# A change to a kernel

A Trainium2 kernel in Tile. Each change is traced through the code before it is run; then its result is given, and at the end why.

## The inputs

From the reference program:

~~~python
D_MODEL = 1024
BATCH = 1
SEQ = 1024
DEPTH = 1
DEC_BATCH = 8
DEC_SEQ = 1
PAST_LEN = 4096
PAGE_SIZE = 128
GLA_HEADS = 4
GLA_DK = 64
GLA_DV = 128
GLA_GATE_RANK = 16
GLA_GATE_NORM = 16.0
GLA_CHUNK = 64
MLA_HEADS = 4
MLA_NOPE = 128
MLA_ROPE = 64
MLA_V = 128
MLA_Q_RANK = 256
MLA_KV_RANK = 128
ROPE_THETA = 10000.0
Q_BLOCK = 128
MLA_SCALE = 1.0 / math.sqrt(MLA_NOPE + MLA_ROPE)
D_FF = 2816
EPS = 1e-6
GLA_WIDTH = GLA_HEADS * GLA_DV
MLA_WIDTH = MLA_HEADS * MLA_V
MIX_WIDTH = GLA_WIDTH + MLA_WIDTH
IN_SPLITS = (GLA_HEADS * GLA_DK, GLA_HEADS * GLA_DK, GLA_WIDTH, GLA_WIDTH, GLA_GATE_RANK,
             MLA_Q_RANK, MLA_KV_RANK, MLA_ROPE)
IN_WIDTH = sum(IN_SPLITS)
kernel_name = "hymba_gla_mla_macaron_step"
_first_inputs = setup_inputs
_narrow_inputs = setup_inputs
~~~

The reference program's inputs, by name, type and shape:

~~~text
x_prompt: float32 [1, 1024, 1024]
x_sample: float32 [8, 1, 1024]
cache_kv: float32 [1, 320, 128, 128]
cache_pe: float32 [1, 320, 128, 64]
state_gla: float32 [1, 8, 4, 64, 128]
page_table: int32 [8, 32]
ffn1_norm_w: float32 [1, 1024]
ffn1_w_gate: float32 [1, 1024, 2816]
ffn1_w_up: float32 [1, 1024, 2816]
ffn1_w_down: float32 [1, 2816, 1024]
mix_norm_w: float32 [1, 1024]
w_in: float32 [1, 1024, 2000]
gla_w_a_up: float32 [1, 16, 256]
gla_b_a: float32 [1, 256]
gla_norm_w: float32 [1, 128]
mla_q_norm_w: float32 [1, 256]
mla_w_uq: float32 [1, 256, 768]
mla_kv_norm_w: float32 [1, 128]
mla_w_uk: float32 [1, 128, 4, 128]
mla_w_uv: float32 [1, 128, 4, 128]
w_out: float32 [1, 1024, 1024]
ffn2_norm_w: float32 [1, 1024]
ffn2_w_gate: float32 [1, 1024, 2816]
ffn2_w_up: float32 [1, 1024, 2816]
ffn2_w_down: float32 [1, 2816, 1024]
final_norm_w: float32 [1024]
~~~

## The kernel

This version passes the check below. Parts that the changes do not touch are left out, as marked.

~~~python
import math
from contextlib import ExitStack
import numpy as np
import concourse.bass as bass
import concourse.tile as tile
from concourse import mybir
from concourse._compat import with_exitstack
F32 = mybir.dt.float32
F32R = mybir.dt.float32r
BF = mybir.dt.bfloat16
I32 = mybir.dt.int32
U8 = mybir.dt.uint8
AF = mybir.ActivationFunctionType
OP = mybir.AluOpType
AX = mybir.AxisListType
PSUM = bass.MemoryType.PSUM
DRAM = bass.MemoryType.DRAM
P = 128
D = 1024
KD = D // P
SEQ = 1024
NS = 8
T = SEQ + NS
BL = 260
# ... lines 25 to 27 left out
NP = FF // P // 2
# ... lines 29 to 31 left out
PAST = 4096
NPOOL = 320
NEG = -1.0e30
COL_Q, COL_K, COL_V, COL_G, COL_A, COL_CQ, COL_CKV, COL_KPE = 0, 256, 512, 1024, 1536, 1552, 1808, 1936
# ... lines 36 to 63 left out
def hybrid_step(ctx: ExitStack, tc: tile.TileContext, I, O, C):
    nc = tc.nc
    V, S, PE, GP = nc.vector, nc.scalar, nc.tensor, nc.gpsimd
    ld = nc.sync
    def pool(name, bufs=1, **kw):
# ... lines 69 to 74 left out
    def split(out_h, out_l, src, eng=V):
        S.activation(out_h, src, AF.Copy)
        eng.tensor_sub(out_l, src, out_h)
    def mm3(ps, pairs):
        n = 3 * len(pairs)
        i = 0
        for wh, wl, xh, xl in pairs:
            for w_, x_ in ((wh, xh), (wh, xl), (wl, xh)):
                PE.matmul(ps, w_, x_, start=i == 0, stop=i == n - 1)
                i += 1
    const = ctx.enter_context(tc.tile_pool(name="const", bufs=1))
    dram = ctx.enter_context(tc.tile_pool(name="dram", bufs=1, space=DRAM))
    ident = const.tile([P, P], F32, name="ident")
# ... lines 88 to 103 left out
    def sumsq(acc, sqp, src, m, n, eng=None):
# ... lines 105 to 111 left out
        ps = rbank()
# ... lines 113 to 120 left out
    def spread_all(R, r, sqp, L, scale=1.0):
# ... lines 122 to 128 left out
    def rstd(R, acc, sqp, s, inv_n, scale=1.0):
# ... lines 130 to 133 left out
    def spread(r, sqp, ps, n, scale=1.0):
# ... lines 135 to 139 left out
        raw = rawp.tile([P, KD, P], F32, name="raw", tag="raw")
# ... lines 141 to 145 left out
    N = [(cs.stop - cs.start) // 2 for cs in CH]
# ... lines 147 to 157 left out
                h, l = [pl.tile([P, 4, n], F32R, name=f"b{z}{i}", bufs=1) for z in "hl"]
# ... lines 159 to 178 left out
    def left_blocks(w, p, plain=False):
        raw = []
        for j in range(2):
            t = rawp.tile([P, 4, 2 * P], F32, name="raw", tag="raw")
# ... lines 183 to 195 left out
        s1, s2, s4 = [cr.tile([P, 4, P], F32, name="sl", tag="sl", bufs=3) for _ in range(3)]
# ... lines 197 to 212 left out
                p = pab.tile([P, 512], F32, name="pp", tag="pp")[:, :n]
# ... lines 214 to 234 left out
                p = pab.tile([P, 512], F32, name="pp", tag="pp")[:, :n]
# ... lines 236 to 238 left out
    def first_steps(wg, wu, B, k0, loaded, between=None):
# ... lines 240 to 250 left out
    KG = [list(range(k, min(k + 2, NP))) for k in range(0, NP, 2)]
    NT = N[0] + N[1]
# ... lines 253 to 263 left out
    def gate_up(wg, wu, B, k0, start, loaded):
        steps = [(p, (0, 1)) for p in range(k0, NP)] + [(p, (1,)) for p in range(k0)]
# ... lines 266 to 290 left out
    def down(Q, order, U, x, each, last_split):
# ... lines 292 to 295 left out
        def make(b, g):
            _, place, how = plan[b]
# ... lines 298 to 300 left out
        def load(b, g):
            i, place, _ = plan[b]
# ... lines 303 to 306 left out
            raw = rawp.tile([P, 2, NT], F32, name="traw", tag="raw")[:, :k]
# ... lines 308 to 316 left out
        steps = [(b, g) for b in range(7) for g in order]
        ahead = load(*steps[0])
        for n, (b, g) in enumerate(steps):
            i = plan[b][0]
            th, tl, ah, al = ahead
            if g == order[0]:
                c0b = [pab.tile([P, 512], F32, name="pp", tag="pp") for _ in range(2)]
                c1b = [pab.tile([P, 512], F32, name="pp", tag="pp") for _ in range(4)]
                bank = [[c0b[m // 2][:, m % 2 * 256:m % 2 * 256 + 256] for m in range(4)], [t[:, :N[1]] for t in c1b]]
# ... lines 326 to 329 left out
            for m in range(4):
                ms = slice(m * P, m * P + P)
                for kk in range(len(KG[g])):
                    first, last = g == order[0] and kk == 0, g == order[-1] and kk == len(KG[g]) - 1
# ... lines 334 to 369 left out
    rw_cm, rawp = pool("raw", 4, side="right")
# ... lines 371 to 377 left out
    tiles = [(t * P, P, I["x_prompt"][0, t * P:(t + 1) * P, :]) for t in range(8)] + [(SEQ, NS, I["x_sample"][:, 0, :])]
    xin = [xp.tile([P, D], F32, name=f"xin{i}", bufs=1) for i in range(9)]
    def fetch_x(i, t):
        n, src = tiles[i][1:]
# ... lines 382 to 403 left out
    def natural(c, q, ts):
        dgs = [token_factor(i, c) for i in ts]
        for hf in range(2):
            for i, dg in zip(ts, dgs):
# ... lines 408 to 416 left out
                for h in range(2):
                    a, e = max(o, h * N[c]), min(o + n, (h + 1) * N[c])
                    if a < e:
                        w_ = nw1[:, 4 * hf:4 * hf + 4].rearrange("p (m o) -> p m o", o=1).to_broadcast([P, 4, e - a])
# ... lines 421 to 446 left out
    def order(k0):
# ... lines 448 to 508 left out
        S.activation(hi, x, AF.Copy, scale=nwm[:, m:m + 1])
# ... lines 510 to 532 left out
        for _ in range(2 if b < 6 else 8):
# ... lines 534 to 558 left out
    for t_ in (qpp, qlp):
        GP.memset(t_, 0.0)
# ... lines 561 to 566 left out
    bb = gp.tile([P, 2, T], F32, name="bb")
    vn = gp.tile([P, 8, 512], F32, name="vn")
    psX_cm, psx = pool("psX", 1, space=PSUM)
    ps_cm, ps = pool("psA", 3, space=PSUM)
    psG_cm, psg = pool("psG", 2, space=PSUM)
    def bank(name="ps"):
        return ps.tile([P, 512], F32, name=name, tag="ps")
    rbank = bank
# ... lines 575 to 579 left out
    def win_weights(src):
        with tc.high_priority(offset=AHEAD):
            return (*wtile(src), src.shape[1])
    def win_tile(src, evict, wt=None, blocks=BLKS3):
        if wt is None:
            wt = win_weights(src)
        h, l, n = wt
        for s in blocks:
            p = mbank()[:, :s.stop - s.start]
            xh, xl = xparts(s)
            mm3(p[:n], [(h[:, k, :n], l[:, k, :n], xh[:, k], xl[:, k]) for k in range(KD)])
            with tc.high_priority(offset=AHEAD):
# ... lines 592 to 600 left out
    wt = [win_weights(w_in[:, c:c + P]) for c in (COL_CKV, COL_CQ)]
    for blocks in (BLKS[:2], BLKS[2:]):
# ... lines 603 to 605 left out
        for w_, ev in zip(wt, (ev_ckv, ev_cq(0))):
            win_tile(None, ev, w_, blocks)
    win_tile(w_in[:, COL_CQ + P:COL_CQ + 2 * P], ev_cq(1), blocks=BLKS)
    raw = rawp.tile([P, KD, P], F32, name="raw", tag="raw")
    ld.dma_start(raw[:, :, :64], w_in[:, COL_KPE:COL_KPE + 64].rearrange("(k p) f -> p k f", p=P))
    ld.dma_start(raw[:, :, 64:80], w_in[:, COL_A:COL_A + 16].rearrange("(k p) f -> p k f", p=P))
    wh = wp.tile([P, KD, P], F32R, name="wh", tag="wh")
    wl = wp.tile([P, KD, P], F32R, name="wl", tag="wl")
    with tc.high_priority(offset=AHEAD):
        split(wh[:, :, :80], wl[:, :, :80], raw[:, :, :80])
# ... lines 616 to 622 left out
    def ev_ka(p, s):
        n = s.stop - s.start
        V.tensor_mul(kraw[:, s], p[:64], R[:64, s])
        al = pr.tile([P, BL], F32, name="al", tag="al", bufs=1)
        V.tensor_mul(al[64:80, :n], p[64:80], R[64:80, s])
        for t in range(2):
            z = bank()
            PE.matmul(z[:, :n], wau[64:80, t * P:(t + 1) * P], al[64:80, :n], start=True, stop=True)
            a_ = le[:, t, s]
            V.tensor_scalar(a_, z[:, :n], ba[:, t:t + 1], None, op0=OP.add)
            V.tensor_scalar(bb[:, t, s], a_, 0.0, None, op0=OP.min)
            V.scalar_tensor_tensor(a_, bb[:, t, s], 2.0, a_, op0=OP.mult, op1=OP.subtract)
    win_tile(None, ev_ka, (wh, wl, 80), BLKS)
    S.activation(le, le, AF.Exp)
    S.activation(le, le, AF.Ln, bias=1.0)
    V.tensor_sub(bb, bb, le)
    for t in range(2):
        for c in range(8):
            cs = slice(c * P, (c + 1) * P)
            V.tensor_tensor_scan(bb[:, t, cs], ones, bb[:, t, cs], 0.0, op0=OP.mult, op1=OP.add)
    def store_tokens(src, w, s0, n, dst, keep=None):
        p = bank()
        PE.transpose(p[:n, :w], src[:w, s0:s0 + n], ident[:w, :w])
        o = keep if keep is not None else pr.tile([P, P], F32, name="o_", tag="o_")
        V.tensor_copy(o[:n, :w], p[:n, :w])
# ... lines 648 to 655 stand in the diff
        sw = pool_.tile([P, W], F32, name="sw", tag="sw", bufs=1)[:, :L]
        for r in range(0, n, 64):
            S.activation(sw[r:r + 32], src[r + 32:r + 64], AF.Copy)
            S.activation(sw[r + 32:r + 64], src[r:r + 32], AF.Copy)
        V.tensor_mul(sw[:n], sw[:n], sin)
        V.tensor_mul(dst, src, cos)
        V.tensor_add(dst, dst, sw[:n])
    lat = ckv
    kp = pr.tile([64, T], F32, name="kp", tag="kp", bufs=1)
    for s in BLKS:
        n = s.stop - s.start
        acc = pr.tile([P, BL], F32, name="acc", tag="acc")
        sumsq(acc, pr, ckv[:, s], 0, n)
        Rk = pr.tile([P, BL], F32, name="Rk", tag="Rk")
        rstd(Rk[:, :n], acc, pr, s, 1.0 / 128)
        acc = pr.tile([P, BL], F32, name="acc", tag="acc")
        for m in range(2):
            sumsq(acc, pr, cq[:, m, s], m, n)
        Rq = pr.tile([P, BL], F32, name="Rk", tag="Rk")
        rstd(Rq[:, :n], acc, pr, s, 1.0 / 256, scale=MLA_SCALE)
        V.scalar_tensor_tensor(lat[:, s], ckv[:, s], kvw[:, :1], Rk[:, :n], op0=OP.mult, op1=OP.mult)
        for m in range(2):
            V.scalar_tensor_tensor(cq[:, m, s], cq[:, m, s], qw[:, m:m + 1], Rq[:, :n], op0=OP.mult, op1=OP.mult)
    for s in BLKS:
        rope(pr, "ropew", kp[:, s], kraw[:, s], 64, s)
    latd = dram.tile([P, SEQ], F32, name="latd")
    kpd = dram.tile([64, SEQ], F32, name="kpd")
    ld.dma_start(latd, lat[:, :SEQ])
    qnd = dram.tile([P, 2, SEQ], F32, name="qnd")
    ld.dma_start(qnd, cq[:, :, :SEQ])
    ld.dma_start(kpd, kp[:, :SEQ])
    V.tensor_copy(lat_s, lat[:, SEQ:])
    V.tensor_copy(kp_s, kp[:64, SEQ:])
# ... lines 689 to 691 left out
    store_tokens(lat, P, SEQ, NS, O["new_kv_sample"][0, :, 0, :], keep=latn_s)
    store_tokens(kp, 64, SEQ, NS, O["new_pe_sample"][0, :, 0, :])
    w_uq, w_uk, w_uv = I["mla_w_uq"][0], I["mla_w_uk"][0], I["mla_w_uv"][0]
    wq = pr.tile([P, 2, 6, P], F32, name="wq", bufs=1)
    for k in range(2):
        src = w_uq[k * P:(k + 1) * P].rearrange("p (h d) -> p h d", h=4)
# ... lines 698 to 700 left out
    ld.dma_start(uk, w_uk)
    ss = slice(SEQ, T)
    qs_n = pr.tile([P, 6, NS], F32, name="qs_n", bufs=1)
    qrs = pr.tile([P, 2, NS], F32, name="qrs", bufs=1)
    p = bank().rearrange("p (h x) -> p h x", h=8)
# ... lines 706 to 709 left out
    for t in range(2):
        rope(pr, "ropew", qrs[:, t], qs_n[:, 4 + t], P, ss)
        for hh in range(2):
            a = slice(64 * hh, 64 * hh + 64)
            V.tensor_copy(qpp[:64, :, 2 * t + hh], qrs[a, t])
    for h in range(4):
        p = bank()
        PE.transpose(p[:, :P], uk[:, h], ident)
# ... lines 718 to 721 left out
    for t in range(2):
        win_tile(w_in[:, COL_Q + t * P:COL_Q + (t + 1) * P],
                 lambda p, s, t=t: V.scalar_tensor_tensor(q2[:, t, s], p, 0.125, R[:, s], op0=OP.mult, op1=OP.mult))
# ... lines 725 to 733 left out
    for t_ in qts + [qd] + sds + sts:
        GP.memset(t_, 0.0)
    J = 4
    NU = PAST // (P * J)
# ... lines 738 to 740 left out
    kb = const.tile([P, NU], I32, name="kb")
    ld.dma_start(kb, C["keybase"])
    idx = const.tile([P, NU, NS], I32, name="idx")
    for u in range(NU):
        V.tensor_scalar(idx[:, u], pt, P // J, None, op0=OP.mult)
# ... lines 746 to 752 left out
    def halves(ap, s):
        v_ = ap.rearrange("p t (n two s) -> p t n two s", two=2, s=s)
        return v_[:, :, :, 0, :], v_[:, :, :, 1, :]
    def levels(qr, st):
        hs = slice(qr * 256, qr * 256 + 256)
        B_, K_, Q_ = bb[:, :, hs], k2[:, :, hs], q2[:, :, hs]
        for li, sz in enumerate((64, 32, 16, 8, 4, 2, 1)):
# ... lines 760 to 776 left out
            for hh in range(2):
                pp = slice(64 * hh, 64 * hh + 64)
# ... lines 779 to 793 left out
        for t in range(2):
            for hh in range(2):
                pp = slice(64 * hh, 64 * hh + 64)
# ... lines 797 to 801 left out
    def gla_norm(src, n, gk, tag="on"):
        ss = gk.tile([P, 8], F32, name="gss", tag="gss")
        on = gk.tile([P, 4, P], F32, name="on", tag=tag, bufs=1)
# ... lines 805 to 818 left out
    def chunks(qr):
# ... lines 820 to 823 left out
        S.activation(qe, B_, AF.Exp, scale=1.0 / 16)
# ... lines 825 to 830 left out
        S.activation(ke, ke, AF.Exp, scale=1.0 / 16)
        (GP if qr < 2 else V).tensor_mul(ke, ke, k2[:, :, hs].rearrange("p t (c i) -> p t c i", i=P))
        for c in range(2):
            ch = qr * 2 + c
            cs = slice(c * P, (c + 1) * P)
            po = bank().rearrange("p (h v) -> p h v", h=4)
            for t in range(2):
# ... lines 838 to 847 left out
                for hh in range(2):
                    pp, vs = slice(64 * hh, 64 * hh + 64), slice(hh * P, (hh + 1) * P)
# ... lines 850 to 857 left out
    for c in range(2):
        vw = []
        for kg in range(2):
            raw = rawp.tile([P, 4, 256], F32, name="vraw", tag="raw")
# ... lines 862 to 868 left out
        for t in range(9):
# ... lines 870 to 874 left out
            for k in range(KD):
                h, l = vw[k // 4]
                for x_, w_ in ((xh, h), (xl, h), (xh, l)):
                    PE.matmul(p[:n, :256], x_[:, k], w_[:, k % 4, :], start=i == 0, stop=i == 3 * KD - 1)
                    i += 1
            cs = slice(c * 256, (c + 1) * 256)
            if t < 8:
                with tc.high_priority(offset=AHEAD):
                    S.activation(vn[:, t, cs], p[:, :256], AF.Copy, scale=rtok[:, t:t + 1])
            else:
                vs_ = gk.tile([NS, 256], F32, name="vs_", tag="on", bufs=NON)
                S.activation(vs_, p[:n, :256], AF.Copy, scale=rtok[:n, t:t + 1])
                ld.dma_start(vsd[:, cs], vs_)
    chunks(0)
    G = []
# ... lines 890 to 894 left out
    def gate(h):
        if h < 3:
            g = gk.tile([P, T], F32, name="G", tag="G", bufs=3)
            G.append({s.start: g[:, s] for s in BLKS3})
        else:
            G.append({s.start: gk.tile([P, 512], F32, name="G3", tag=t, bufs=b)[:, :s.stop - s.start]
# ... lines 901 to 908 left out
    S.activation(sm, bb[:, :, SEQ:], AF.Exp, scale=1.0 / 16)
    osn = gk.tile([P, 4, NS], F32, name="osn", bufs=1)
    for t in range(2):
        qp = gk.tile([P, NS, 2], F32, name="qp", tag="qp")
        GP.memset(qp, 0.0)
        for hh in range(2):
            pp = slice(64 * hh, 64 * hh + 64)
            V.tensor_copy(qp[pp, :, hh], q2[pp, t, SEQ:])
        po_ = bank().rearrange("p (b x) -> p b x", x=2)
        for b0 in range(0, NS, 4):
# ... lines 919 to 922 left out
            for hh in range(2):
                src = vsd[b0:b0 + 4, (2 * t + hh) * P:(2 * t + hh + 1) * P]
                ld.dma_start(vb[64 * hh:64 * hh + 64], src.rearrange("(o b) v -> o b v", o=1).to_broadcast([64, 4, P]))
            for b in range(4):
                k_ = k2[:, t, SEQ + b0 + b:SEQ + b0 + b + 1]
                V.tensor_scalar_mul(vb[:, b], vb[:, b], k_)
                V.scalar_tensor_tensor(S0[:, b], S0[:, b], sm[:, t, b0 + b:b0 + b + 1], vb[:, b], op0=OP.mult, op1=OP.add)
# ... lines 930 to 932 left out
    p = bank().rearrange("p (h v) -> p h v", h=4)
    for h in range(4):
        PE.transpose(p[:NS, h], osn[:, h], ident)
    p = gla_norm(p, NS, gk)
    S.activation(Y[:, :, SEQ:], p[:, :, :NS], AF.Copy, scale=gw[:, :1])
# ... lines 938 to 943 left out
    chunks(3)
    gate(3)
    gate_out()
    early_raw = []
    for srcs in ([qnd[:, 0]], [qnd[:, 1]], [latd], [kpd, kpd]):
        raw = rawp.tile([P, SEQ], F32, name="raw", tag="raw")
        w = P // len(srcs)
        for i, src in enumerate(srcs):
            ld.dma_start(raw[i * w:(i + 1) * w], src)
        early_raw.append(raw)
    close(wp_cm)
    close(x_cm)
    close(psW_cm)
    psD_cm, psd = pool("psD", 2, space=PSUM, side="right")
    def dbank(name="pd"):
        return psd.tile([P, 512], F32, name=name, tag="pd")
    ym_cm, ymp = pool("ymla", side="right")
    ym_h = ymp.tile([P, 4, T], F32R, name="ym_h")
# ... lines 962 to 969 stand in the diff
    qbp = ep.tile([P, NS, 2, 32], F32, name="qbp", bufs=1)
    dpT = ep.tile([P, J, 4, 32], F32, name="dpT", bufs=1)
    for t_ in (qbl, qbp, dpT):
        GP.memset(t_, 0.0)
    for dst, src, nb in ((qbl, qlp, 4), (qbp, qpp, 2)):
        for cb in range(nb):
            for a in range(4):
# ... lines 977 to 1028 stand in the diff
        for bi in range(4):
# ... lines 1030 to 1083 stand in the diff
    close(ps_cm)
    close(psX_cm)
    ps_cm, ps = pool("psA_", 2, space=PSUM)
    psB_cm, psc = pool("psB", 3, space=PSUM)
    psO_cm, pso = pool("psO", 1, space=PSUM)
    qn_cm, qnp = pool("qn")
    qn_h = qnp.tile([P, 2, SEQ], F32R, name="qn_h")
    qn_l = qnp.tile([P, 2, SEQ], F32R, name="qn_l")
    lat_h = qnp.tile([P, SEQ], F32R, name="lat_h")
    lat_l = qnp.tile([P, SEQ], F32R, name="lat_l")
    kp_h = qnp.tile([P, SEQ], F32R, name="kp_h")
    kp_l = qnp.tile([P, SEQ], F32R, name="kp_l")
    a_cm, ap_ = pool("attn", 2)
    for h_, l_, raw in zip((qn_h[:, 0], qn_h[:, 1], lat_h, kp_h), (qn_l[:, 0], qn_l[:, 1], lat_l, kp_l), early_raw):
        split(h_, l_, raw)
    causal = ap_.tile([P, P], F32, name="causal", bufs=1)
    ld.dma_start(causal, C["causal"])
    identb = ap_.tile([P, P], BF, name="identb", bufs=1)
    causalb = ap_.tile([P, P], BF, name="causalb", bufs=1)
    V.tensor_copy(identb, ident)
    V.tensor_copy(causalb, causal)
    QB = [slice(256 * m, 256 * m + 256) for m in range(4)]
    def uq_tile(srcs):
        raw = ap_.tile([P, 2, P], F32, name="uqr", tag="uqr", bufs=1)
        o = 0
        for src in srcs:
            n = src.shape[1]
            ld.dma_start(raw[:, :, o:o + n], src.rearrange("(k p) f -> p k f", p=P))
            o += n
        h = ap_.tile([P, 2, P], F32R, name="uqh", tag="uqh", bufs=1)
# ... lines 1114 to 1237 stand in the diff
    close(psO_cm)
    close(psB_cm)
    close(ps_cm)
    close(psD_cm)
    psW_cm, psw = pool("psW_", 2, space=PSUM, side="right")
    ps_cm, pab = pool("ps_", 6, space=PSUM)
    qp_cm, qp = pool("q_")
    cb_cm, cb0 = pool("blocks0_")
    xt_cm, xtp = pool("xT_")
    yg_cm, ygp = pool("yg_", side="right")
    wp_cm, wp = pool("wp_", 2, side="right")
    rbank = wbank
    yg_h = ygp.tile([P, 4, T], F32R, name="yg_h")
    yg_l = ygp.tile([P, 4, T], F32R, name="yg_l")
    x2d = [dram.tile([P, KD, 2 * N[c]], F32, name=f"x2d{c}") for c in range(2)]
    Rc = [xtp.tile([P, 520], F32, name=f"Rc{c}") for c in range(2)]
    for h in range(4):
        raw = rawp.tile([P, SEQ], F32, name="yraw", tag="raw")
        i, o = ((2, 0), (2, 256), (2, 512), (2, 768))[h]
        GP.tensor_copy(raw[:1, :1], f32(ym_h[:1, i, o:o + 1]))
        ld.dma_start(raw, ygs[:, h, :SEQ])
        split(yg_h[:, h, :SEQ], yg_l[:, h, :SEQ], raw)
    raw = rawp.tile([P, 4, NS], F32, name="yrs", tag="raw")
    ld.dma_start(raw, ygs[:, :, SEQ:])
    split(yg_h[:, :, SEQ:], yg_l[:, :, SEQ:], raw)
    def two(ap):
        return ap.rearrange("p (h t) -> p h t", h=2)
    def project(c):
        n = N[c]
        q4 = [halved(new_q()) for _ in range(2)]
        acc = xtp.tile([P, 520], F32, name="acc", tag="acc", bufs=1)
        for m in range(KD):
            with tc.high_priority(offset=AHEAD):
                wt = wtile(I["w_out"][0][:, m * P:(m + 1) * P])
            x = q4[m // 4][:, m % 4, :, :n]
            ld.dma_start(x, two(xsp[:, m, CH[c]]))
            for hs in ([slice(0, 2)] if c == 0 else [slice(0, 1), slice(1, 2)]):
                w_ = (hs.stop - hs.start) * n
                g = slice(CH[c].start + hs.start * n, CH[c].start + hs.stop * n)
                p = pbank()[:, :w_]
                mm3(p, [(wt[0][:, 4 + k], wt[1][:, 4 + k], ym_h[:, k, g], ym_l[:, k, g]) for k in range(4)]
                    + [(wt[0][:, k], wt[1][:, k], yg_h[:, k, g], yg_l[:, k, g]) for k in range(4)])
                xs = x[:, hs]
                pv = p.rearrange("p (h t) -> p h t", t=n)
                with tc.high_priority(offset=AHEAD):
# ... lines 1283 to 1286 left out
                else:
                    sq = wp.tile([P, 512], F32, name="sq", tag="sq", bufs=2)[:, :w_].rearrange("p (h t) -> p h t", t=n)
# ... lines 1289 to 1294 left out
        for m in range(KD):
            x = q4[m // 4][:, m % 4, :, :n]
            V.scalar_tensor_tensor(x, x, nw2[:, m:m + 1], two(Rc[c][:, :2 * n]), op0=OP.mult, op1=OP.mult)
# ... lines 1298 to 1311 left out
    def start2(i):
        nonlocal qa_cm, dn_cm, dn
        if i == NP:
# ... lines 1315 to 1317 left out
            quarter(Q2, qa, I["ffn2_w_down"][0], "a11", order(K2))
# ... lines 1319 to 1338 left out
    def half(c, t, hf, bank):
        n, o, _ = tokens_of(c, t)
# ... lines 1341 to 1344 left out
    def factor(a, b, r):
        V.tensor_add(r, a, b)
        V.tensor_scalar(r, r, 1.0 / D, EPS, op0=OP.mult, op1=OP.add)
        GP.tensor_tensor(r, r, mhalf[:r.shape[0], :1], op=OP.pow)
    def final(c, t):
# ... lines 1350 to 1352 left out
        pts = [half(c, t, hf, wbank) for hf in range(2)]
# ... lines 1354 to 1370 left out
    def final_first():
        pts, y0 = [], []
        def stats(i):
# ... lines 1374 to 1376 left out
            y0.append(tlp.tile([P, 512], F32, name=f"y0{i}", bufs=1))
# ... lines 1378 to 1380 left out
        for i, (c, t) in enumerate(ends):
            if i + 1 < len(ends):
                stats(i + 1)
            n, _, dst = tokens_of(c, t)
# ... lines 1385 to 1389 left out
    ready = [(0, 0), (0, 1), (1, 4), (1, 5)]
    def each2(b, g):
        if b in (4, 5):
            if left:
                c, m = left.pop(0)
                raw = rawp.tile([P, 2, 520], F32, name="xraw", tag="raw")[:, :, :2 * N[c]]
# ... lines 1396 to 1427 left out
def kernel(**inputs):
# ... lines 1429 to 1434 left out
    arrays, I, O, C = {}, {}, {}, {}
    for name in _INS:
        a = _np.ascontiguousarray(inputs[name])
        arrays[f"in_{name}_dram"] = a
        I[name] = nc.dram_tensor(f"in_{name}_dram", a.shape, _mybir.dt.from_np(a.dtype), kind="ExternalInput").ap()
# ... lines 1440 to 1443 left out
    for i, (name, shape) in enumerate(_OUTS):
# ... lines 1445 to 1449 left out
~~~

## The check

Each version is built for the chip and then run in the instruction-level simulator with its race detector on. The run must end, and the outputs must be finite and agree with the reference within bounds. A version can fail by a data race, a semaphore race, a deadlock, NaN or inf, wrong values, a read of memory that it has not written, or a refusal by the build. The simulator fills memory that was never written with NaN and refuses most reads of bytes that still belong to an earlier tile. Tile gives a tile its slot at its first write; tiles of one tag take their slots in the order in which the code first writes them, while other ready work may be reordered; a deadlock over slots is found when the kernel is built.

## Change 1, to the kernel above

~~~diff
--- before.py
+++ after.py
@@ -648,8 +648,8 @@
         ld.dma_start(dst, o[:n, :w])
     def rope(pool_, tag, dst, src, n, s):
         L = s.stop - s.start
-        W = 512 if tag == "pp" else BL
-        w = pool_.tile([P, 2 * W], F32, name="ropew", tag=tag, bufs=3 if tag == "pp" else 1)
+        W = 512 if tag == "raw" else BL
+        w = rawp.tile([P, 2 * W], F32, name="ropew", tag="raw") if tag == "raw" else pool_.tile([P, 2 * W], F32, name="ropew", tag=tag, bufs=1)
         cos, sin = w[:n, :L], w[:n, W:W + L]
         ld.dma_start(cos, C["cos"][:n, s])
         ld.dma_start(sin, C["sin"][:n, s])
@@ -962,8 +962,6 @@
     ym_l = ymp.tile([P, 4, T], F32R, name="ym_l")
     e_cm, ep = pool("dec", 2, side="right")
     oT = ep.tile([P, NS, 4], F32, name="oT", bufs=1)
-    uv = ep.tile([P, 4, P], F32, name="uv", bufs=1)
-    ld.dma_start(uv, w_uv)
     dsel = ep.tile([P, 272], F32, name="dsel", bufs=1)
     ld.dma_start(dsel, C["dsel"])
     qbl = ep.tile([P, NS, 4, 32], F32, name="qbl", bufs=1)
@@ -977,52 +975,62 @@
                 S.activation(dst[32 * a:32 * a + 32, :, cb, 4 * a:4 * a + 4], src[32 * cb:32 * cb + 32, :, :4], AF.Copy)
     grp = {}
     ready = {}
-    def prepare(g, u):
-        kvs, kts, pts = [], [], []
+    def fetch(g, u):
+        got = []
         for b2 in range(2):
-            kvt = ep.tile([P, 2, J, P], F32, name="kvt", tag="kvt", bufs=3)
-            pet = ep.tile([P, 2, J, 64], F32, name="pet", tag="pet", bufs=3)
+            kvt = ep.tile([P, 2, J, P], F32, name="kvt", tag="kvt", bufs=4)
+            pet = ep.tile([P, 2, J, 64], F32, name="pet", tag="pet", bufs=2)
             for bi in range(2):
                 b = 4 * g + 2 * b2 + bi
                 off = bass.IndirectOffsetOnAxis(ap=idx[:, u, b:b + 1], axis=0)
                 for t_, rows in ((kvt[:, bi], kv_rows), (pet[:, bi], pe_rows)):
                     GP.indirect_dma_start(out=t_.rearrange("p j c -> p (j c)"), out_offset=None, in_=rows, in_offset=off)
-            kT = ep.tile([P, 2, J, P], F32, name="kT", tag="kT", bufs=2)
-            V.transpose(kT.rearrange("p b j c -> p (b j c)"), kvt.rearrange("p b j c -> p (b j c)"))
-            peT = ep.tile([P, 2, J, 64], F32, name="peT", tag="peT", bufs=2)
-            V.transpose(peT.rearrange("p b j c -> p (b j c)"), pet.rearrange("p b j c -> p (b j c)"))
-            for bi in range(2):
-                kvs.append(kvt[:, bi])
-                kts.append(kT[:, bi])
-                pts.append(peT[:, bi])
-        ready[g, u] = kvs, kts, pts
+            got.append((kvt, pet))
+        ready[g, u] = got, []
+    def turn(g, u, i):
+        got, out = ready[g, u]
+        src = got[i // 2][i % 2]
+        t_ = ep.tile(list(src.shape), F32, name=("kT", "peT")[i % 2], tag=("kT", "peT")[i % 2], bufs=2)
+        V.transpose(t_.rearrange("p b j c -> p (b j c)"), src.rearrange("p b j c -> p (b j c)"))
+        out.append(t_)
     def softmax(g, u, sc, n, pout):
         stat = grp[g][0]
         V.tensor_reduce(stat[:, 0, u:u + 1], sc[:, :n], AX.X, OP.max, negate=True)
         S.activation(pout[:, :n], sc[:, :n], AF.Exp, bias=stat[:, 0, u:u + 1], accum_out=stat[:, 1, u:u + 1])
     rows = [slice(32 * bi, 32 * bi + 32) for bi in range(4)]
-    def dec_unit(g, u):
+    live = {}
+    def dec_scores(g, u):
         if u == 0:
-            grp[g] = (ep.tile([P, 3, NU + 1], F32, name="stat", tag="stat"), ep.tile([P, NU + 1, P], F32, name="oc", tag="oc", bufs=1))
-        oc = grp[g][1]
-        kvs, kts, pts = ready.pop((g, u))
+            grp[g] = [ep.tile([P, 3, NU + 1], F32, name="stat", tag="stat"), None]
+        got, out = ready.pop((g, u))
         d = dbank("dsc")
-        sc, pTp, po = d[:, :P], d[:, P:384], d[:, 384:]
-        steps = [(qbl, kts, cb) for cb in range(4)] + [(qbp, pts, cb) for cb in range(2)]
-        for n, (q_, k_, cb) in enumerate(steps):
+        sc = d[:, :P]
+        live[g, u] = d, [got[bi // 2][0][:, bi % 2] for bi in range(4)]
+        steps = [(qbl, 0, cb) for cb in range(4)] + [(qbp, 1, cb) for cb in range(2)]
+        for n, (q_, i, cb) in enumerate(steps):
             for bi in range(4):
-                PE.matmul(sc[rows[bi]].rearrange("p (j k) -> p j k", j=J), q_[:, 4 * g + bi, cb], k_[bi][:, :, 32 * cb:32 * cb + 32],
-                          start=n == 0, stop=n == 5)
+                PE.matmul(sc[rows[bi]].rearrange("p (j k) -> p j k", j=J), q_[:, 4 * g + bi, cb],
+                          out[2 * (bi // 2) + i][:, bi % 2, :, 32 * cb:32 * cb + 32], start=n == 0, stop=n == 5)
+    def dec_softmax(g, u):
         pp = ep.tile([P, P], F32, name="dpp", tag="dpp")
-        softmax(g, u, sc, P, pp)
+        softmax(g, u, live[g, u][0][:, :P], P, pp)
+        live[g, u] += (pp,)
+    def dec_turn(g, u):
+        d, _, pp = live[g, u]
+        pTp = d[:, P:384]
         for j in range(J):
             for a in range(4):
                 PE.matmul(pTp[rows[a], 64 * j:64 * j + 64], pp[:, 32 * j:32 * j + 32], dsel[:, 64 * a:64 * a + 64], start=True, stop=True)
         S.activation(dpT.rearrange("p j t r -> p (j t) r")[:, :, :16], pTp.rearrange("p (x r) -> p x r", r=16), AF.Copy)
+    def dec_values(g, u):
+        d, kvs, _ = live.pop((g, u))
+        po = d[:, 384:]
+        if u == 0:
+            grp[g][1] = ep.tile([P, NU + 1, P], F32, name="oc", tag="oc", bufs=1)
         for j in range(J):
             for bi in range(4):
                 PE.matmul(po[rows[bi]], dpT[:, j, bi], kvs[bi][:, j], start=j == 0, stop=j == J - 1)
-        S.activation(oc[:, u], po, AF.Copy)
+        S.activation(grp[g][1][:, u], po, AF.Copy)
     def dec_combine(g):
         stat, oc = grp[g]
         p = dbank()
@@ -1030,54 +1038,57 @@
             b = 4 * g + bi
             PE.matmul(p[rows[bi], :NS], qlp[:, b], lat_s, start=True, stop=False)
             PE.matmul(p[rows[bi], :NS], qpp[:64, b], kp_s, start=False, stop=True)
+        yield
         sn = ep.tile([P, NS], F32, name="sn", tag="sn")
         V.tensor_add(sn, p[:, :NS], newmask[:, g * NS:(g + 1) * NS])
         pn = ep.tile([P, NS], F32, name="pn", tag="pn")
         softmax(g, NU, sn, NS, pn)
+        yield
         p = dbank()
         PE.transpose(p[:NS, :P], pn, ident)
         pnT = ep.tile([NS, P], F32, name="pnT", tag="pnT", bufs=1)
         V.tensor_copy(pnT, p[:NS, :P])
+        yield
         p = dbank()
         PE.matmul(p[:, :P], pnT, latn_s, start=True, stop=True)
         V.tensor_copy(oc[:, NU], p[:, :P])
+        yield
         cx = [ep.tile([P, 32], F32, name=f"cx{i}", tag=f"cx{i}", bufs=1) for i in range(4)]
         for t_ in cx[::2]:
             V.memset(t_, 0.0)
         V.tensor_reduce(cx[0][:, 0:1], stat[:, 0, :], AX.X, OP.min)
         V.transpose(cx[1], cx[0])
+        yield
         V.tensor_reduce(cx[2][:, 16:20], cx[1][:, :16].rearrange("p (a h) -> p h a", h=4), AX.X, OP.min)
         V.tensor_copy(cx[2][:, :16].rearrange("p (a h) -> p a h", h=4),
                       cx[2][:, 16:20].rearrange("p (o h) -> p o h", o=1).to_broadcast([P, 4, 4]))
         V.transpose(cx[3], cx[2])
+        yield
         S.activation(stat[:, 2, :], stat[:, 0, :], AF.Exp, bias=cx[3][:, 0:1], scale=-1.0)
+        yield
         V.tensor_mul(stat[:, 1, :], stat[:, 1, :], stat[:, 2, :])
         V.tensor_reduce(cx[2][:, 20:21], stat[:, 1, :], AX.X, OP.add)
+        yield
         om = ep.tile([P, P], F32, name="om", tag="om", bufs=1)
         V.tensor_scalar_mul(om, oc[:, 0], stat[:, 2, 0:1])
         for u in range(1, NU + 1):
             V.scalar_tensor_tensor(om, oc[:, u], stat[:, 2, u:u + 1], om, op0=OP.mult, op1=OP.add)
+            if u % 3 == 0:
+                yield
         lr = ep.tile([P, P], F32, name="lr", tag="lr", bufs=1)
         V.tensor_scalar_mul(lr, ones, cx[2][:, 20:21])
+        yield
         p = dbank()
         PE.matmul(p[:, :16], om, dsel[:, 256:], start=True, stop=True)
         PE.matmul(p[:, 16:32], lr, dsel[:, 256:], start=True, stop=True)
+        yield
         V.reciprocal(cx[0][:, :16], p[:, 16:32])
         V.tensor_mul(oT[:, 4 * g:4 * g + 4].rearrange("p b r -> p (b r)"), p[:, :16], cx[0][:, :16])
     for h in range(4):
         t, hh = h // 2, h % 2
         ld.dma_start(O["new_gla_prompt"][0, 0, h], sds[t][64 * hh:64 * hh + 64, hh * P:(hh + 1) * P])
     units = [(g, u) for g in range(2) for u in range(NU)]
-    def decode(n):
-        for _ in range(min(n, len(units))):
-            g, u = units.pop(0)
-            dec_unit(g, u)
-            if units:
-                prepare(*units[0])
-            if u == NU - 1:
-                dec_combine(g)
-    prepare(*units[0])
-    decode(2)
+    fetch(*units[0])
     close(gw_cm)
     close(g_cm)
     close(psG_cm)
@@ -1114,124 +1125,247 @@
         l = ap_.tile([P, 2, P], F32R, name="uql", tag="uql", bufs=1)
         split(h, l, raw)
         return h, l
-    pend = None
-    for t in range(2):
-        hs2 = slice(2 * t, 2 * t + 2)
-        wt = uq_tile([w_uq[:, (2 * t + hh) * 192 + P:(2 * t + hh) * 192 + 192] for hh in range(2)])
-        qs = [ap_.tile([P, SEQ], F32R, name=f"qs{hh}", tag=f"qs{hh}", bufs=1) for hh in range(2)]
-        for s in (slice(0, 512), slice(512, SEQ)):
-            p = bank()
-            mm3(p, [(wt[0][:, k], wt[1][:, k], qn_h[:, k, s], qn_l[:, k, s]) for k in range(2)])
-            qpr = ap_.tile([P, 512], F32, name="qpr", tag="qpr", bufs=1)
-            rope(ap_, "pp", qpr, p, P, s)
-            for hh in range(2):
-                a, c = slice(64 * hh, 64 * hh + 64), slice(64 - 64 * hh, 128 - 64 * hh)
-                S.activation(qs[hh][a, s], qpr[a], AF.Copy)
-                V.tensor_sub(qs[hh][c, s], qpr[a], qs[hh][a, s])
-        if pend:
-            outputs(*pend)
-            pend = None
-        v_h = ap_.tile([P, 8, 256], F32R, name="v_h", tag="v_h", bufs=1)
-        v_l = ap_.tile([P, 8, 256], F32R, name="v_l", tag="v_l", bufs=1)
-        uv_h = ap_.tile([P, 256], F32R, name="uv_h", tag="uv_h", bufs=1)
-        uv_l = ap_.tile([P, 256], F32R, name="uv_l", tag="uv_l", bufs=1)
-        split(uv_h, uv_l, uv[:, hs2].rearrange("p h d -> p (h d)"))
-        for j in range(8):
-            js = slice(j * P, (j + 1) * P)
-            p = bank()[:, :256]
-            PE.matmul(p, lat_h[:, js], uv_h, start=True, stop=False)
-            PE.matmul(p, lat_l[:, js], uv_h, start=False, stop=False)
-            PE.matmul(p, lat_h[:, js], uv_l, start=False, stop=True)
-            split(v_h[:, j], v_l[:, j], p)
+    traced = tc.nc.cur_bb.bb.instructions
+    first = len(traced)
+    W, UK, UV, Qm = {}, {}, {}, {}
+    qs_ = [ap_.tile([P, SEQ], F32R, name=f"qs{hh}", bufs=1) for hh in range(2)]
+    v_h, v_l = [ap_.tile([P, 8, 256], F32R, name=f"v_{z}", bufs=1) for z in "hl"]
+    k_h, k_l = [ap_.tile([P, SEQ], F32R, name=f"k_{z}", bufs=1) for z in "hl"]
+    slack = []
+    def tick():
+        if slack and next(slack[0], slack) is slack:
+            slack.pop(0)
+    def load_uk(h):
+        ukr = ap_.tile([P, P], F32, name="ukr", tag="ukr", bufs=1)
+        ld.dma_start(ukr, w_uk[:, h])
+        UK[h] = [ap_.tile([P, P], F32R, name=f"uk_{z}", tag=f"uk_{z}", bufs=1) for z in "hl"]
+        split(*UK[h], ukr)
+    def load_uv(t):
+        uvr = rawp.tile([P, 2, P], F32, name="uvr", tag="raw")
+        ld.dma_start(uvr, w_uv[:, 2 * t:2 * t + 2])
+        UV[t] = [ap_.tile([P, 256], F32R, name=f"uv_{z}", tag=f"uv_{z}", bufs=1) for z in "hl"]
+        split(*UV[t], uvr.rearrange("p h d -> p (h d)"))
+    def load_uq(h):
+        W[h] = uq_tile([w_uq[:, h * 192:h * 192 + P]])
+    def load_uqr(t):
+        W["r", t] = uq_tile([w_uq[:, (2 * t + hh) * 192 + P:(2 * t + hh) * 192 + 192] for hh in range(2)])
+    def rotary(t, b):
+        s, wt, qs = slice(512 * b, 512 * b + 512), W["r", t], qs_
+        p = bank()
+        mm3(p, [(wt[0][:, k], wt[1][:, k], qn_h[:, k, s], qn_l[:, k, s]) for k in range(2)])
+        qpr = ap_.tile([P, 512], F32, name="qpr", tag="qpr", bufs=1)
+        rope(ap_, "raw", qpr, p, P, s)
         for hh in range(2):
-            h = 2 * t + hh
-            wt = uq_tile([w_uq[:, h * 192:h * 192 + P]])
-            uk_h = ap_.tile([P, P], F32R, name="uk_h", tag="uk_h", bufs=1)
-            uk_l = ap_.tile([P, P], F32R, name="uk_l", tag="uk_l", bufs=1)
-            ukr = ap_.tile([P, P], F32, name="ukr", tag="ukr", bufs=1)
-            ld.dma_start(ukr, w_uk[:, h])
-            split(uk_h, uk_l, ukr)
-            k_h = ap_.tile([P, SEQ], F32R, name="k_h", tag="k_h", bufs=1)
-            k_l = ap_.tile([P, SEQ], F32R, name="k_l", tag="k_l", bufs=1)
-            for b in range(2):
-                s = slice(b * 512, b * 512 + 512)
-                p = bank()
-                mm3(p, [(uk_h, uk_l, lat_h[:, s], lat_l[:, s])])
-                split(k_h[:, s], k_l[:, s], p)
-            def scores(m):
-                s = QB[m]
-                p = bank()[:, :256]
-                mm3(p, [(wt[0][:, k], wt[1][:, k], qn_h[:, k, s], qn_l[:, k, s]) for k in range(2)])
-                q_h = ap_.tile([P, 256], F32R, name="q_h", tag="q_h")
-                q_l = ap_.tile([P, 256], F32R, name="q_l", tag="q_l")
-                split(q_h, q_l, p)
-                prs = []
-                for qi in range(2):
-                    i = 2 * m + qi
-                    ql, qg = slice(qi * P, (qi + 1) * P), slice(i * P, (i + 1) * P)
-                    keys = (i + 1) * P
-                    mx = ap_.tile([P, 8], F32, name="mx", tag="mx", bufs=4)
-                    pp = ap_.tile([P, SEQ], F32, name="pp", tag="pp", bufs=3)
-                    parts = []
-                    for c, k0 in enumerate(range(0, keys, 512)):
-                        n = min(512, max(256, keys - k0))
-                        ks = slice(k0, k0 + n)
-                        diag = k0 <= i * P < k0 + 512
-                        sc = psc.tile([P, 512], F32, name="sc", tag="sc")
-                        PE.matmul(sc[:, :n], q_h[:, ql], k_h[:, ks], start=True, stop=False)
-                        PE.matmul(sc[:, :n], q_h[:, ql], k_l[:, ks], start=False, stop=False)
-                        PE.matmul(sc[:, :n], q_l[:, ql], k_h[:, ks], start=False, stop=False)
-                        PE.matmul(sc[:, :n], qs[hh][:, qg], kp_h[:, ks], start=False, stop=False)
-                        PE.matmul(sc[:, :n], qs[hh][:, qg], kp_l[:, ks], start=False, stop=not diag)
-                        if diag:
-                            PE.matmul(sc[:, i * P - k0:i * P - k0 + P], identb, causalb, start=False, stop=True)
-                        n = min(512, keys - k0)
-                        V.tensor_reduce(mx[:, c:c + 1], sc[:, :n], AX.X, OP.max, negate=True)
-                        parts.append((sc, k0, n))
-                    bias = mx[:, 0:1]
-                    if len(parts) == 2:
-                        V.tensor_tensor(mx[:, 2:3], mx[:, 0:1], mx[:, 1:2], op=OP.min)
-                        bias = mx[:, 2:3]
-                    for c, (sc, k0, n) in enumerate(parts):
-                        S.activation(pp[:, k0:k0 + n], sc[:, :n], AF.Exp, bias=bias, accum_out=mx[:, 3 + c:4 + c])
-                    tot = mx[:, 3:4]
-                    if len(parts) == 2:
-                        V.tensor_add(mx[:, 5:6], mx[:, 3:4], mx[:, 4:5])
-                        tot = mx[:, 5:6]
-                    V.reciprocal(mx[:, 6:7], tot)
-                    V.tensor_scalar_mul(pp[:, :keys], pp[:, :keys], mx[:, 6:7])
-                    if qi == 0:
-                        V.memset(pp[:, keys:keys + P], 0.0)
-                    prs.append(pp)
-                return prs
-            def outputs(m, prs, h, hh, v_h, v_l):
-                nk = 2 * m + 2
-                pts = []
-                for j in range(0, nk, 2):
-                    pT_h = ap_.tile([P, 2, 256], F32R, name="pT_h", tag="pT_h", bufs=3)
-                    pT_l = ap_.tile([P, 2, 256], F32R, name="pT_l", tag="pT_l", bufs=3)
-                    p = bank().rearrange("p (j q) -> p j q", j=2)
-                    for jj in range(2):
-                        for qi in range(2):
-                            PE.transpose(p[:, jj, qi * P:(qi + 1) * P], prs[qi][:, (j + jj) * P:(j + jj + 1) * P], ident)
-                    with tc.high_priority(offset=100):
-                        split(pT_h, pT_l, p)
-                    pts += [(pT_h[:, 0], pT_l[:, 0]), (pT_h[:, 1], pT_l[:, 1])]
-                p = pso.tile([P, 512], F32, name="po", tag="po")[:, :256]
-                vs = slice(hh * P, (hh + 1) * P)
-                mm3(p, [(v_h[:, j, vs], v_l[:, j, vs], *pts[j]) for j in range(nk)])
-                split(ym_h[:, h, m * 256:(m + 1) * 256], ym_l[:, h, m * 256:(m + 1) * 256], p)
-            for m in range(4):
-                prs = scores(m)
-                if pend:
-                    outputs(*pend)
-                pend = (m, prs, h, hh, v_h, v_l)
-                decode(1)
-    outputs(*pend)
+            a, c = slice(64 * hh, 64 * hh + 64), slice(64 - 64 * hh, 128 - 64 * hh)
+            S.activation(qs[hh][a, s], qpr[a], AF.Copy)
+            V.tensor_sub(qs[hh][c, s], qpr[a], qs[hh][a, s])
+    def values(t, j):
+        js, (uv_h, uv_l) = slice(j * P, (j + 1) * P), UV[t]
+        p = bank()[:, :256]
+        for i, (l_, r_) in enumerate(((lat_h, uv_h), (lat_l, uv_h), (lat_h, uv_l))):
+            PE.matmul(p, l_[:, js], r_, start=i == 0, stop=i == 2)
+        split(v_h[:, j], v_l[:, j], p)
+    def keys(h, b):
+        s = slice(b * 512, b * 512 + 512)
+        p = bank()
+        mm3(p, [(*UK[h], lat_h[:, s], lat_l[:, s])])
+        split(k_h[:, s], k_l[:, s], p)
+    def queries(h, m):
+        p = bank()[:, :256]
+        wt, s = W[h], QB[m]
+        mm3(p, [(wt[0][:, k], wt[1][:, k], qn_h[:, k, s], qn_l[:, k, s]) for k in range(2)])
+        Qm[h, m] = [ap_.tile([P, 256], F32R, name=f"q_{z}", tag=f"q_{z}") for z in "hl"]
+        split(*Qm[h, m], p)
+    def scores(h, m, qi):
+        (q_h, q_l), qs = Qm[h, m], qs_[h % 2]
+        i = 2 * m + qi
+        ql, qg, keys_ = slice(qi * P, (qi + 1) * P), slice(i * P, (i + 1) * P), (i + 1) * P
+        parts = []
+        for k0 in range(0, keys_, 512):
+            n = min(512, max(256, keys_ - k0))
+            ks = slice(k0, k0 + n)
+            diag = k0 <= i * P < k0 + 512
+            sc = psc.tile([P, 512], F32, name="sc", tag="sc")
+            PE.matmul(sc[:, :n], q_h[:, ql], k_h[:, ks], start=True, stop=False)
+            PE.matmul(sc[:, :n], q_h[:, ql], k_l[:, ks], start=False, stop=False)
+            PE.matmul(sc[:, :n], q_l[:, ql], k_h[:, ks], start=False, stop=False)
+            PE.matmul(sc[:, :n], qs[:, qg], kp_h[:, ks], start=False, stop=False)
+            PE.matmul(sc[:, :n], qs[:, qg], kp_l[:, ks], start=False, stop=not diag)
+            if diag:
+                PE.matmul(sc[:, i * P - k0:i * P - k0 + P], identb, causalb, start=False, stop=True)
+            parts.append((sc, min(512, keys_ - k0)))
+        return parts, ap_.tile([P, 8], F32, name="mx", tag="mx", bufs=4)
+    def maximum(parts, mx):
+        for c, (sc, n) in enumerate(parts):
+            V.tensor_reduce(mx[:, c:c + 1], sc[:, :n], AX.X, OP.max, negate=True)
+        if len(parts) == 2:
+            V.tensor_tensor(mx[:, 2:3], mx[:, 0:1], mx[:, 1:2], op=OP.min)
+    def exps(parts, mx, qi):
+        pps = []
+        for c, (sc, n) in enumerate(parts):
+            pp = ap_.tile([P, 512], F32, name="pp", tag="pp", bufs=6)
+            bias = mx[:, 2:3] if len(parts) == 2 else mx[:, 0:1]
+            S.activation(pp[:, :n], sc[:, :n], AF.Exp, bias=bias, accum_out=mx[:, 3 + c:4 + c])
+            pps.append((pp, n))
+        if qi == 0:
+            V.memset(pp[:, n:n + P], 0.0)
+        return pps
+    def factor(parts, mx):
+        tot = mx[:, 3:4]
+        if len(parts) == 2:
+            V.tensor_add(mx[:, 5:6], mx[:, 3:4], mx[:, 4:5])
+            tot = mx[:, 5:6]
+        V.reciprocal(mx[:, 6:7], tot)
+    def scale(pps, mx):
+        for pp, n in pps:
+            S.activation(pp[:, :n], pp[:, :n], AF.Copy, scale=mx[:, 6:7])
+    class Values:
+        def __init__(self, h, m, prs):
+            self.h, self.m, self.prs, self.n = h, m, prs, m + 1
+            self.ps, self.pts, self.po = {}, {}, None
+        def turn(self, j):
+            if j < self.n:
+                p = self.ps[j] = bank().rearrange("p (j q) -> p j q", j=2)
+                for jj in range(2):
+                    for qi in range(2):
+                        k = (2 * j + jj) * P
+                        PE.transpose(p[:, jj, qi * P:(qi + 1) * P], self.prs[qi][k // 512][0][:, k % 512:k % 512 + P], ident)
+        def part(self, j):
+            if j < self.n:
+                t = self.pts[j] = [ap_.tile([P, 2, 256], F32R, name=f"pT_{z}", tag=f"pT_{z}", bufs=3) for z in "hl"]
+                split(*t, self.ps[j])
+        def product(self, j):
+            if j >= self.n:
+                return
+            if j == 0:
+                self.po = pso.tile([P, 512], F32, name="po", tag="po")[:, :256]
+            vs = slice((self.h % 2) * P, (self.h % 2 + 1) * P)
+            pt_h, pt_l = self.pts[j]
+            for jj in range(2):
+                k = 2 * j + jj
+                for i, (w_, x_) in enumerate(((v_h, pt_h), (v_h, pt_l), (v_l, pt_h))):
+                    PE.matmul(self.po, w_[:, k, vs], x_[:, jj], start=k + i == 0, stop=k == 2 * self.n - 1 and i == 2)
+        def out(self):
+            s = slice(self.m * 256, (self.m + 1) * 256)
+            split(ym_h[:, self.h, s], ym_l[:, self.h, s], self.po)
+    load_uqr(0)
+    rotary(0, 0)
+    load_uk(0)
+    keys(0, 0)
+    load_uv(0)
+    values(0, 0)
+    values(0, 1)
+    rotary(0, 1)
+    load_uq(0)
+    queries(0, 0)
+    for i in range(4):
+        turn(*units[0], i)
+    steps = [(h, m) for h in range(4) for m in range(4)]
+    old = None
+    for i, (h, m) in enumerate(steps):
+        g, u = units[i]
+        after = units[i + 1] if i + 1 < len(units) else None
+        new = steps[i + 1] if i + 1 < len(steps) else None
+        if after:
+            fetch(*after)
+        s0 = scores(h, m, 0)
+        dec_scores(g, u)
+        maximum(*s0)
+        if m == 3 and h < 3:
+            load_uk(h + 1)
+            if h == 1:
+                load_uqr(1)
+                load_uv(1)
+            else:
+                load_uq(h + 1)
+        pr0 = exps(*s0, 0)
+        dec_softmax(g, u)
+        tick()
+        if after:
+            turn(*after, 0)
+        s1 = scores(h, m, 1)
+        maximum(*s1)
+        factor(*s0)
+        if old:
+            old.turn(0)
+            old.turn(1)
+            old.part(0)
+            old.part(1)
+        tick()
+        dec_turn(g, u)
+        pr1 = exps(*s1, 1)
+        if after:
+            turn(*after, 1)
+        tick()
+        if m == 3 and h == 1:
+            rotary(1, 0)
+        if old:
+            old.product(0)
+            old.turn(2)
+            old.part(2)
+        scale(pr0, s0[1])
+        factor(*s1)
+        tick()
+        if i and h % 2 == 0:
+            values(h // 2, 2 * m)
+        if after:
+            turn(*after, 2)
+        if old:
+            old.product(1)
+            old.turn(3)
+            old.part(3)
+        dec_values(g, u)
+        tick()
+        scale(pr1, s1[1])
+        if i and h % 2 == 0:
+            values(h // 2, 2 * m + 1)
+        if m == 1:
+            keys(h, 1)
+        if m == 3 and h < 3:
+            keys(h + 1, 0)
+            if h == 1:
+                rotary(1, 1)
+                load_uq(2)
+        if after:
+            turn(*after, 3)
+        if old:
+            old.product(2)
+        tick()
+        if new:
+            queries(*new)
+        if old:
+            old.product(3)
+            old.out()
+        old = Values(h, m, (pr0, pr1))
+        if u == NU - 1:
+            slack.append(dec_combine(g))
+    old.turn(0)
+    old.turn(1)
+    old.part(0)
+    old.part(1)
+    tick()
+    for j in range(4):
+        old.product(j)
+        old.turn(j + 2)
+        tick()
+        old.part(j + 2)
+        tick()
+    old.out()
+    while slack:
+        tick()
+    uv = rawp.tile([P, 4, P], F32, name="uvr", tag="raw")
+    ld.dma_start(uv, w_uv)
     for h in range(4):
         p = dbank()
         PE.matmul(p[:, :NS], uv[:, h], oT[:, :, h], start=True, stop=True)
         split(ym_h[:, h, SEQ:], ym_l[:, h, SEQ:], p[:, :NS])
+    last = {}
+    for ins in list(traced[first:]):
+        if ins.engine in (mybir.EngineType.PE, mybir.EngineType.Activation, mybir.EngineType.DVE):
+            if ins.engine in last:
+                tc.add_manual_dep(ins, last[ins.engine].name, mybir.DependencyInfo(
+                    mybir.DependencyClass.NoSync, mybir.DependencyReason.DATA), reason="in the order of the text")
+            last[ins.engine] = ins
     close(a_cm)
     close(qn_cm)
     close(e_cm)
~~~

### Trace

1. The hunks in order.
 - `rope`: the wide variant takes its cos/sin tile from `rawp`, tag `raw`, instead of `ap_` tag `pp`.
 - `uv` (2048 B per partition) leaves `ep`.
 - `prepare` becomes `fetch` and `turn`; `kvt` goes from 3 to 4 slots, `pet` from 3 to 2.
 - `dec_unit` becomes `dec_scores`, `dec_softmax`, `dec_turn` and `dec_values`; `oc` is now created in `dec_values`.
 - `dec_combine` becomes a generator with yields.
 - `prepare(...)` and `decode(2)` become `fetch(*units[0])`.
 - The attention loop becomes 16 interleaved steps. `pp` becomes six tiles of 512, `uv` goes through `rawp`, and a closing loop chains PE, Activation and DVE instructions with `add_manual_dep`.

2. `rope`: is the `raw` tile big enough and free? It is [P, 1024] F32, 4096 B, equal to the `[P, KD, P]` tiles of that tag. `cos` is columns 0 to 511 and `sin` 512 to 1023. The four `raw` slots hold `early_raw`, whose last readers, `split(h_, l_, raw)`, stand before the first `rotary`. The call passes `"raw"`, so `sw` also has W = 512. Closed.

3. Space in `ep`: one more `kvt` adds 2·4·128·4 = 4096 B, one fewer `pet` frees 2048 B, and `uv` frees 2048 B, for a sum of 0. In `ap_`, `pp` goes from 3·4096 to 6·2048 B, also 0. No growth appears here.

4. Slots of `kvt` and `pet`. Unit 0 takes kvt 2 and pet 2. In the prelude `turn(*units[0], i)` for i = 0..3 reads kvt0, pet0, kvt1, pet1. Step 0 fetches unit 1: kvt slots 3 and 4, and pet slots whose readers (turns 1 and 3) are already in the text. Step 1 fetches unit 2: unit 0's kvt were last read in `dec_values` of step 0. `out` is [kT0, peT0, kT1, peT1], and `out[2 * (bi // 2) + i]` picks kT for i = 0 and peT for i = 1. `kT` and `peT` (2 slots) are refilled after `dec_scores` has read them. Closed.

5. `pp`, 6 slots. For m = 3, `old` (m = 2) holds 4 and `pr0` takes 2, making 6. `pr1` needs 2 more. Before it, `old.turn(0)` and `old.turn(1)` read blocks 0 to 3, the whole of `prs[0][0]` and `prs[1][0]`, so 2 are free. For m = 0 after m = 3 the count is 4 + 1 + 1. The zero fill `pp[:, n:n + P]` for qi = 0 has n at most 384, inside 512. Closed.

6. PSUM in attention. `sc` has 3 banks: `s0` holds at most 2 and is read by `maximum` and `exps` before `s1` is written. `ps` has 2 banks: `turn(0)` and `turn(1)` fill both, `part(0)` and `part(1)` free them, and later users each evict at once. `po` is freed by `out()` at the end of each step. Pools total 2 + 3 + 1 + 2 = 8 banks. Closed.

7. Rewritten operands. Does `values(1, 0)` in step 8 overwrite `v_h` still wanted by `old` = (1, 3)? `old.product(0)` reads blocks 0 and 1 first, and step 8 writes only blocks 0 and 1. `keys(h + 1, 0)` follows both scores of m = 3. `rotary(1, 0)` writes `qs` after `s1` of (1, 3). `load_uqr(1)` reuses `uqh` after `queries(1, 3)`, issued at the end of (1, 2). Closed.

8. `pd`, 2 banks. In step 8 `d` of unit 8 is live from `dec_scores` to `dec_values`, and the combine adds one `p` at a time, read before its next `dbank()`. With slots taken from the free ones, 1 + 1 = 2 suffices.

9. `oc`, tag `oc`, `bufs=1`. NU = 4096 / (128·4) = 8, so units 0 to 7 are g = 0 and units 8 to 15 are g = 1. `slack.append(dec_combine(g))` runs at the end of step 7. When does combine(0) last read the first `oc`, relative to the first write of the second? Each step has six calls of `tick()`: after `dec_softmax`, after `old.part(1)`, after `pr1`, after `factor(*s1)`, after `dec_values`, and after `old.product(2)`. Four precede `dec_values`.

10. Step 8 by hand. Tick 1: the two matmuls per row into `p`. Tick 2: `sn`, `pn`, `softmax`. Tick 3: transpose and `pnT`. Tick 4: `V.tensor_copy(oc[:, NU], p[:, :P])` into the first `oc`. Then `dec_values(1, 0)` meets `if u == 0`, makes the second `oc`, and writes it with `S.activation(grp[g][1][:, u], po, AF.Copy)`.
 Tick 5: `cx[0]`, `cx[1]`. Tick 6: `cx[2]`, `cx[3]`. Step 9, tick 7: `S.activation(stat[:, 2, :], stat[:, 0, :], AF.Exp, ...)`. Tick 8: the multiply and reduce. Tick 9: `om` from `oc[:, 0]` to `oc[:, 3]`. Tick 10: up to u = 6. Tick 11: u = 7 and 8, the last read of the first `oc`.
 So the second tile's first write stands in the text before the first tile's reads.

11. Could the scheduler move the combine ahead of that write? Without the closing loop it could: the copy into the second `oc` would wait while ACT took the exponential. The closing loop collects every instruction of `traced[first:]` on PE, Activation and DVE, and ties each to the one before it on the same engine, "in the order of the text". Both ACT instructions are traced in that range, so the exponential of tick 7 must come after the copy of `dec_values(1, 0)`.

12. The cycle:
 - The copy into the second `oc` needs the only slot of the tag, held until the reads in ticks 9 to 11.
 - Those reads use `stat[:, 2, ...]`, which the exponential writes.
 - The exponential is chained on ACT behind the copy.
 No instruction of the cycle can go first. `stat` has the pool's two slots and is no part of it. Creating `oc` lazily moves its first write only past tick 4, where seven more ticks are needed.

13. The remaining place: `uv` at the end comes from `rawp` by DMA before the four matmuls read it, and `oT` is complete because `while slack: tick()` drains both combines. Closed.

14. Weighing: the slot cycle on `oc` depends on program text and the chain, not on timing, and it is met during scheduling, before simulation. No other fault was found. The remaining doubt is whether the manual edges bind the scheduler as their reason string says; without them the cycle would dissolve. The forecast is a deadlock over the slot of `oc`, reported when the kernel is built.

Verdict before the run: it deadlocks (chance of passing: 9 in 100).

### Result

The version deadlocked.

~~~text
DeadlockException: Deadlock detected!
Tile pet_14152 (needed by I-14158, InstDMACopy from kernel.py::987) is waiting for a slot of tag 'pet' (without tag= or offset=, a tile's tag is its name) of pool 'dec' (bufs=2); all of that tag's slots are held by pet_13907, pet_14138.
Tile oc_14074 (needed by I-14091, InstActivation from kernel.py::1033) is waiting for a slot of tag 'oc' (without tag= or offset=, a tile's tag is its name) of pool 'dec' (bufs=1); all of that tag's slots are held by oc_12408.
Tile kvt_14327 (needed by I-14331, InstDMACopy from kernel.py::987) is waiting for a slot of tag 'kvt' (without tag= or offset=, a tile's tag is its name) of pool 'dec' (bufs=4); all of that tag's slots are held by kvt_13892, kvt_13906, kvt_14137, kvt_14151.
If the tiles on a line above must be live at the same time, raise bufs= for their tag or give some of them another tag.
  line 1580, in kernel: with _tile.TileContext(nc) as tc:
~~~

## Trying a fix

Steps 9 to 12 found it: `oc_14074`, needed by activation I-14091 at line 1033, waits for the one `oc` slot, held by `oc_12408`. The `pet` and `kvt` lines follow from that stall. A repair must finish the first combine before that write; a second slot needs 4608 unproven bytes.

~~~diff
--- before.py
+++ after.py
@@ -1027,4 +1027,6 @@
         po = d[:, 384:]
         if u == 0:
+            while slack:
+                tick()
             grp[g][1] = ep.tile([P, NU + 1, P], F32, name="oc", tag="oc", bufs=1)
         for j in range(J):
~~~

In `dec_values(1, 0)` the rest of `dec_combine(0)` now stands before the second `oc` is written, so the exponential and all reads of the first one precede that copy in the chain. No tile grows. During the drain `d` holds one `pd` bank and one `p` at a time the other. The risk is a fault that the deadlock hid in the later steps, in space or in a race. Chance of passing: 77 in 100.

The patched version passed the check.

The run confirms that the deadlock is gone and that no other fault shows in the check; it was not run on a chip. The patch cures the fault. "A repair must finish the first combine" asks too much: with one slot and the chain kept, it is enough that its pieces up to the last read of the old `oc`, the eleventh, stand before the write. By the printed code even that is more than needed: the exponential of piece 7 must stand before the copy on ACT, while pieces 8 to 11 are DVE work and may follow it if no DVE instruction that waits on the copy stands before them; this was not run. The drain gives up spreading pieces 5 to 13 over later work. The same drain could stand where the combine is queued, at the end of step 7; that was not run.

## Why change 1 failed

The rule is in the message (a tile waits while its tag's slots are held) and in the chain built by `add_manual_dep`: when work is cut into pieces, engine order follows the text and the tag's slots are all held, no read of the tile to be freed, and nothing such a read needs, may come by the chain or by data after the first write of the next tile. In the starting kernel the whole `dec_combine(g)` ran before the next `dec_unit`, and there was no chain.

On a chip. The build stops while the instructions are being ordered, so no program exists and nothing reaches a chip.

The trace in hindsight. The forecast was right. Steps 9 to 12 decided it. Recounted: six ticks a step, four before `dec_values`, reads in pieces 9 to 11, 8 PSUM banks, `ep` change 0 B. The last sentence of step 12 credits the wrong thing: Tile gives the slot at the first write, and that write stands in `dec_values` after tick 4 wherever `oc` is created, so creating it lazily moves nothing. On the closing doubt of step 14, the message fits manual edges that do bind the scheduler, though it does not print an edge. Step 11's statement that without the loop the combine could move ahead is an inference, not run. The patched version keeps the chain and the single slot and passes, as expected if the place of the reads in the text was the fault.

To carry over. When work is cut into pieces spread over later steps and a chain fixes engine order to the text, check for each tag whose slots are all held that no read of the tile to be freed, and nothing such a read needs, is ordered by the chain or by data behind the first write of the next tile. Placing all of it before that write in the text is enough where a read is the last access of the tile to be freed.
